# A change to a kernel

A Trainium2 kernel in raw Bass. Each change is traced through the code before it is run; then its result is given, and at the end why.

## The inputs

From the reference program:

~~~python
D_MODEL = 1024
BATCH = 1
SEQ = 512
DEPTH = 2
N_BRANCH = 4
BRANCH_WIDTH = 512
CONV_TAPS = 3
SC_WIDTH = BRANCH_WIDTH
NSA_HEADS = 8
NSA_KV_GROUPS = 2
NSA_HPG = NSA_HEADS // NSA_KV_GROUPS
NSA_HEAD_DIM = BRANCH_WIDTH // NSA_HEADS
CMP_BLOCK = 32
CMP_STRIDE = 16
SEL_BLOCK = 64
SEL_TOP_N = 16
SEL_Q_CHUNK = 32
WINDOW = 512
WIN_Q_BLOCK = 128
ROPE_THETA = 500000.0
ROPE_DIM = NSA_HEAD_DIM // 4
FORCE_SCORE = 1.0e4
RET_HEADS = 4
RET_HEAD_DIM = BRANCH_WIDTH // RET_HEADS
RET_CHUNK = 128
RET_THETA = 10000.0
POOL_WINDOWS = (2, 4, 8, 16)
POOL_GROUPS = 4
POOL_GROUP_DIM = BRANCH_WIDTH // POOL_GROUPS
D_FF = 2816
EPS = 1e-6
NEG_INF = -1e30
IN_SPLITS = (3 * SC_WIDTH, NSA_HEADS * NSA_HEAD_DIM, 3 * 2 * NSA_KV_GROUPS * NSA_HEAD_DIM, 3 * NSA_HEADS, 4 * BRANCH_WIDTH, BRANCH_WIDTH, N_BRANCH * D_MODEL)
D_IN = sum(IN_SPLITS)
kernel_name = 'hybrid_gated_parallel_mixer'
_drawn_inputs = setup_inputs
def setup_inputs(seed: int = 0) -> dict:
    key = jax.random.key(seed)
    ks = jax.random.split(key, 21)
    f32 = jnp.float32
    Dh = NSA_HEAD_DIM
    def nrm(k, shape, scale):
        return jax.random.normal(k, shape, f32) * scale
    def gain(k, shape):
        return 1.0 + 0.02 * jax.random.normal(k, shape, f32)
    return {
        'x': nrm(ks[0], (BATCH, SEQ, D_MODEL), 1.0),
        'norm1_g': gain(ks[1], (DEPTH, D_MODEL)),
        'w_in': nrm(ks[2], (DEPTH, D_MODEL, D_IN), D_MODEL ** -0.5),
        'b_gate': nrm(ks[3], (DEPTH, N_BRANCH * D_MODEL), 0.02),
        'sc_conv': nrm(ks[4], (DEPTH, CONV_TAPS, SC_WIDTH), CONV_TAPS ** -0.5),
        'cmp_pe': nrm(ks[5], (DEPTH, CMP_BLOCK, Dh), 0.1),
        'cmp_w1_k': nrm(ks[6], (DEPTH, CMP_BLOCK, Dh, Dh), (CMP_BLOCK * Dh) ** -0.5),
        'cmp_w2_k': nrm(ks[7], (DEPTH, Dh, Dh), Dh ** -0.5),
        'cmp_w1_v': nrm(ks[8], (DEPTH, CMP_BLOCK, Dh, Dh), (CMP_BLOCK * Dh) ** -0.5),
        'cmp_w2_v': nrm(ks[9], (DEPTH, Dh, Dh), Dh ** -0.5),
        'ret_gn_g': gain(ks[10], (DEPTH, BRANCH_WIDTH)),
        'pool_w': nrm(ks[11], (DEPTH, POOL_GROUPS, POOL_GROUP_DIM, POOL_GROUP_DIM), POOL_GROUP_DIM ** -0.5),
        'pool_scale': gain(ks[12], (DEPTH, BRANCH_WIDTH)),
        'w_branch': nrm(ks[13], (DEPTH, N_BRANCH, BRANCH_WIDTH, D_MODEL), BRANCH_WIDTH ** -0.5),
        'w_o': nrm(ks[14], (DEPTH, D_MODEL, D_MODEL), D_MODEL ** -0.5),
        'norm2_g': gain(ks[15], (DEPTH, D_MODEL)),
        'w_up': nrm(ks[16], (DEPTH, D_MODEL, 2 * D_FF), D_MODEL ** -0.5),
        'ffn_conv': nrm(ks[17], (DEPTH, CONV_TAPS, D_FF), CONV_TAPS ** -0.5),
        'w_down': nrm(ks[18], (DEPTH, D_FF, D_MODEL), D_FF ** -0.5),
        'final_norm_g': gain(ks[19], (D_MODEL,)),
    }
def setup_inputs(seed=0):
    import zlib
    import numpy as np
    out = dict(_drawn_inputs(seed))
    spreads = {}
    factors = {'b_gate': 7.152,
     'ret_gn_g': 7.104,
     'pool_scale': 4.795,
     'norm2_g': 2.95,
     'final_norm_g': 8.054,
     'cmp_pe': 5.866,
     'cmp_w1_k': 3.63,
     'cmp_w2_k': 3.745}
    for name, (base, spread) in spreads.items():
        noise = np.random.default_rng([zlib.crc32(name.encode()), seed]).standard_normal(out[name].shape)
        drawn = base * np.exp(spread * noise) if base else spread * noise
        out[name] = jnp.asarray(drawn.astype(out[name].dtype))
    for name, factor in factors.items():
        out[name] = (out[name] * factor).astype(out[name].dtype)
    return out
~~~

## The kernel

This version passes the check below. Parts that the changes do not touch are left out, as marked.

~~~python
import itertools
from contextlib import ExitStack
import numpy as np
import concourse.bass as bass
from concourse import mybir
F32 = mybir.dt.float32
F32R = mybir.dt.float32r
ALU = mybir.AluOpType
ACT = mybir.ActivationFunctionType
AX = mybir.AxisListType
P = 128
S = 512
D = 1024
DC = D // P
LAYERS = 2
BW = 512
BC = BW // P
FF = 2816
FC = FF // P
HEADS, KV_GROUPS, DH = 8, 2, 64
BLOCK, STRIDE = 32, 16
NCMP = (S - BLOCK) // STRIDE + 1
RH, RD = 4, 128
# ... lines 24 to 26 left out
QT = S // P
# ... lines 28 to 36 left out
DG = 3
GROUPS = D0 + DC * DG
# ... lines 39 to 66 left out
for _i, _n in enumerate(STEP_SLOT):
# ... lines 68 to 73 left out
    if 1 <= _i <= len(VISITS):
        SIDE[_n].append(("scale", _i - 1))
# ... lines 76 to 124 left out
for _slot in SIDE:
    for _e in _slot:
        if _e[0] in ("scores", "scale"):
# ... lines 128 to 130 left out
        if _e[0] in ("cmp_scores", "cmp_scale", "scale", "ret_end", "ret_state") or _e[0] == "conv" and _e[2] == 1:
# ... lines 132 to 145 left out
VEC, NVEC = _columns([("norm1", DC), ("norm2", DC), ("b_gate", 4 * DC), ("sc_conv", 3 * BC), ("ret_gn", BC),
                      ("pool_scale", BC), ("ffn_conv", 3 * FC), ("pe", BLOCK), ("w2k", DH), ("w2v", DH)])
CON, NCON = _columns([("ident", P), ("swap", P), ("ones", P), ("causal", S), ("cmp_mask", QT * NCMP), ("seen", 1),
                      ("eps", 1), ("cos_a", S), ("sin_a", S), ("cos_c", NCMP), ("sin_c", NCMP), ("cos_r", S),
                      ("sin_r", S), ("pool_fix", 16 * 4)])
def build(nc, xT, weights, vec, w1, pool_w, consts, decay, out):
    with ExitStack() as ctx:
        sem = lambda name: ctx.enter_context(nc.semaphore(name))
        KB = 1024
# ... lines 155 to 160 left out
        xg_hi = at("xg_hi", [P, DC, S], F32R, 16 * KB)
        xg_lo = at("xg_lo", [P, DC, S], F32R, 32 * KB)
# ... lines 163 to 200 left out
        R = W + 32 * KB
# ... lines 202 to 211 left out
        work = at("work", [P, 4, S], F32, R)
        rstd = at("rstd", [P, S], F32, R + 8 * KB)
        ssq = at("ssq", [P, S], F32, R + 10 * KB)
# ... lines 215 to 217 left out
        vc_ = at("vec", [P, NVEC], F32, R3)
# ... lines 219 to 235 left out
        pad_out = small[:, 144:146]
        def C(name, n, rows=P):
            return con[0:rows, CON[name]:CON[name] + n]
        def V(name, i=0, n=1):
            return vc_[:, VEC[name] + i:VEC[name] + i + n]
        ident, swap, ones = C("ident", P), C("swap", P), C("ones", P)
        bank = lambda name: ctx.enter_context(nc.psum_tensor(name, [P, S], F32))
        acc = [bank(f"acc{i}") for i in range(2)]
        s_bank = [bank(f"s{i}") for i in range(2)]
        t_bank = [bank(f"t{i}") for i in range(2)]
# ... lines 246 to 259 left out
        spread_ready = sem("spread_ready")
        vec_ready = sem("vec_ready")
# ... lines 262 to 269 left out
        xg_ready = sem("xg_ready")
        ssq_ready = sem("ssq_ready")
        sq_ready = sem("sq_ready")
        root_ready = sem("root_ready")
        inverse_ready = sem("inverse_ready")
        rstd_ready = sem("rstd_ready")
        ssq_zero = sem("ssq_zero")
        tanh_ready = sem("tanh_ready")
        mrg_ready = sem("mrg_ready")
        conv_ready = sem("conv_ready")
        silu_ready = sem("silu_ready")
        act_ready = sem("act_ready")
# ... lines 282 to 287 stand in the diff
            return L * len(S_USES) + S_USES.index(name) + 1
        def t_use(L, name):
            return L * len(T_USES) + T_USES.index(name) + 1
        def v_count(L, name):
            return L * len(V_MADE) + V_MADE.index(name) + 1
        def a_count(L, name):
            return L * len(A_MADE) + A_MADE.index(name) + 1
        def pv_count(L, name):
            return L * len(PV_MADE) + PV_MADE.index(name) + 1
        def s_of(name):
            return s_bank[S_USES.index(name) % 2]
        def t_of(name):
            return t_bank[T_USES.index(name) % 2]
# ... lines 301 to 308 left out
        def spread(a, dims):
            return bass.AP(a.tensor, a.offset, [list(a.ap[0]), *dims])
# ... lines 311 to 316 left out
        def _(sp):
            def load_group(g, slot):
                sp.dma_start(w_raw[:, slot, :],
                             weights[bass.ds(g, 1), :, :].rearrange("a p n -> (a p) n")).then_inc(raw_ready[slot], 16)
            def load_groups(L, first, last):
                with sp.Fori(0, (last - first) // RING) as t:
                    for k in range(RING):
                        g = L * GROUPS + t * RING + (first + k)
                        sp.wait_ge(lo_ready, 1 + 2 * (g - (RING - 1)))
                        load_group(g + 0, (first + k) % RING)
            load_group(0, 0)
            sp.dma_start(vc_[:, :], vec[0, :, :]).then_inc(vec_ready, 16)
            for c in range(DC):
                sp.dma_start(x[:, c, :], xT[:, c, :]).then_inc(x_in[c], 16)
            load_group(1, 1)
            squares = CON["causal"]
            sp.dma_start(con[:, 0:squares], consts[:, 0:squares]).then_inc(square_ready, 16)
            load_group(2, 2)
            sp.dma_start(con[:, squares:], consts[:, squares:]).then_inc(con_ready, 16)
            with sp.Fori(0, LAYERS) as L:
                sp.wait_ge(halves, 1 + L * (2 * GROUPS))
                for k in range(RING):
                    g = RING + k
                    sp.wait_ge(lo_ready, 1 + 2 * (L * GROUPS + (g - (RING - 1))))
                    load_group(L * GROUPS + g, g % RING)
                    if k == 2:
                        sp.dma_start(w2v[DH:P, :], vec[bass.ds(L, 1), 0:DH, VEC["w2v"]:VEC["w2v"] + DH].rearrange("a p n -> (a p) n")).then_inc(w2v_ready, 16)
                    if k < 2:
                        sp.dma_start((w1k, w1v)[k][:, :, :],
                                     w1[bass.ds(L * 2 + k, 1), :, :, :].rearrange("a p l n -> (a p) l n")).then_inc(w1_ready[k], 16)
                load_groups(L, 2 * RING, D0 + RING)
                sp.wait_ge(act_ready, 1 + L * FC + FC)
# ... lines 349 to 355 stand in the diff
        def _(pool):
            def low_half(g, slot):
                pool.wait_ge(hi_ready, g)
                for half in range(2):
                    part = slice(half * CH * P // 2, (half + 1) * CH * P // 2)
                    nc.gpsimd.tensor_tensor(w_lo[:, slot, part], w_raw[:, slot, part], w_hi[:, slot, part].bitcast(F32),
                                            ALU.subtract).then_inc(lo_ready, 1)
            pool.wait_ge(lo_ready, 1 + 4)
            low_half(RING, 2)
# ... lines 365 to 370 stand in the diff
                at_g = L * (2 * GROUPS) + 2 * g
                turns = L * (16 * GROUPS // RING) + 16 * ((g + 2) // RING + 1)
                if loop is not None:
                    at_g = at_g + loop * (2 * per)
                    turns = turns + loop * (16 * per // RING)
                slot = (g + 2) % RING
                act.wait_ge(halves, 1 + at_g)
                act.wait_ge(raw_ready[slot], turns)
                nc.scalar.activation(w_hi[:, slot, :], w_raw[:, slot, :], ACT.Copy).then_inc(hi_ready, 1)
            def root(use, L):
                act.wait_ge(s_done, s_use(L, use))
                act.wait_ge(con_ready, 16)
                nc.scalar.activation(root4, s_of(use)[:, 0:QT], ACT.Sqrt, bias=C("eps", 1),
                                     scale=1.0 / D).then_inc(root_ready, 1)
            def root_spread(use, L):
                act.wait_ge(s_done, s_use(L, use))
                nc.scalar.activation(rstd[:, :], s_of(use)[:, :], ACT.Copy).then_inc(rstd_ready, 1)
            def rotate_partners(L, name):
# ... lines 389 to 403 left out
                else:
                    act.wait_ge(acc_free, 1 + L * TILES + (A_GROUPS + B_TILES.index(name) + 2))
# ... lines 406 to 408 left out
                    act.dma_start(dst[0:64, :], src[64:128, :]).then_inc(rot_ready[i % 2], 16)
                    act.dma_start(dst[64:128, :], src[0:64, :]).then_inc(rot_ready[i % 2], 16)
            act.wait_ge(zero_made, 2)
            nc.scalar.activation(pad_out, pad_out, ACT.Sqrt)
            def first_high(g):
                act.wait_ge(raw_ready[g], 16)
                nc.scalar.activation(w_hi[:, g, :], w_raw[:, g, :], ACT.Copy).then_inc(hi_ready, 1)
            first_high(0)
            act.wait_ge(vec_ready, 16)
            for c in range(DC):
                act.wait_ge(x_in[c], 16)
# ... lines 420 to 432 stand in the diff
                        act.wait_ge(acc_free, 1 + L * TILES + g)
                        nc.scalar.activation((k_cmp[:, :], v_cmp[:, :], kT[:, 0, :], kT[:, 1, :])[g - 1], acc[(g - 1) % 2][:, :],
                                             ACT.Copy).then_inc(acc_free, 1)
                    if g == 3:
                        root_spread("spread1", L)
                    for name in ("k0", "k1", "q0", "q1", "q2", "q3"):
                        if A_AT[name] == g - 1:
                            rotate_partners(L, name)
                    if g == 7:
                        act.wait_ge(v_made, v_count(L, "arg"))
                        nc.scalar.activation(hid_a, hid_a, ACT.Tanh, scale=0.7978845608028654).then_inc(a_made, 1)
                    if g == 11:
                        act.wait_ge(acc_free, 1 + L * TILES + 12)
                        nc.scalar.activation(sc[:, 2, :], sc[:, 2, :], ACT.Tanh, scale=0.5).then_inc(a_made, 1)
                for b in range(B_GROUPS):
                    ahead(L, A_GROUPS + b)
                    if 0 < b and B_TILES[b - 1][0] in ("rq", "rk"):
                        rotate_partners(L, B_TILES[b - 1])
                    if b == 0:
                        act.wait_ge(v_made, v_count(L, "win_v"))
                        act.dma_start(rise, bass.AP(decay.tensor, decay.offset, [[0, P], [P * S, RH], [1, P]])).then_inc(dec_ready, 16)
                        act.dma_start(fall, decay.rearrange("h p n -> p h n")[:, :, P - 8:P]).then_inc(dec_ready, 16)
                    if b == 15:
                        act.wait_ge(acc_free, 1 + L * TILES + (A_GROUPS + 15))
                        act.dma_start(sc[:, 3, :].rearrange("p (g n) -> p g n", g=4),
                                      pool_w[bass.ds(L, 1), :, :, :].rearrange("a p g n -> (a p) g n")).then_inc(pool_w_ready, 16)
                    for n in range(4 * b, 4 * b + 4):
                        for e in SIDE[n]:
                            if e[0] == "cmp_scores":
                                act.wait_ge(v_made, v_count(L, e))
                                nc.scalar.activation(cmp_real, cmp_real, ACT.Exp,
                                                     scale=DH ** -0.5).then_inc(a_made, 1)
                            elif e[0] == "scores":
                                qi, _, js = VISITS[e[1]]
                                w = (qi + 1) * P
                                for g in range(KV_GROUPS):
                                    act.wait_ge(s_free, 1 + s_use(L, (*e, g)) + 1)
                                    for i in range(len(js)):
                                        part, c = pr_of(e[1], g)[:, i * w:(i + 1) * w], g * len(js) + i
                                        ins = nc.scalar.activation(part, part, ACT.Exp, bias=nmax[:, c:c + 1], scale=-1.0,
                                                                   accum_out=den[:, c:c + 1])
                                    ins.then_inc(a_made, 1)
                            elif e[0] == "scale":
# ... lines 476 to 478 left out
                                for g in range(KV_GROUPS):
                                    for i in range(len(js)):
                                        part, c = pr_of(e[1], g)[:, i * w:(i + 1) * w], g * len(js) + i
                                        ins = nc.scalar.activation(part, part, ACT.Copy, scale=scl[e[1] % 2][:, c:c + 1])
                                    ins.then_inc(a_made, 1)
                            elif e[0] == "attn_hi":
                                qi = e[1]
                                act.wait_ge(pv_done, pv_count(L, ("values", LAST_VISIT[qi], 1)))
                                nc.scalar.activation(y_hi[1][:, :, qi * P:(qi + 1) * P], o_bank[qi % 2][:, :].rearrange("p (j n) -> p j n", j=BC),
                                                     ACT.Copy).then_inc(a_made, 1)
                            elif e[0] == "ret_turn":
                                act.wait_ge(t_done, t_use(L, e))
                                act.wait_ge(dec_ready, L * 32 + 32)
                                nc.scalar.activation(rv[:, :, :], t_of(e)[:, :].rearrange("p (k n) -> p k n", k=QT), ACT.Copy,
                                                     scale=fall[:, e[1], 7:8]).then_inc(t_free, 1)
                            elif e[0] == "ret_keys":
                                act.wait_ge(t_done, t_use(L, e))
                                nc.scalar.activation(ret_k, t_of(e)[:, 0:3 * P].rearrange("p (c n) -> p c n", c=3), ACT.Copy).then_inc(t_free, 1)
                            elif e[0] == "ret_state":
                                act.wait_ge(s_done, s_use(L, e))
                                nc.scalar.activation(state, s_of(e)[:, 0:3 * P], ACT.Copy, scale=gamma[e[1]] ** P).then_inc(a_made, 1)
                            elif e[0] == "ret_hi":
                                act.wait_ge(v_made, v_count(L, ("ret_end", e[1])))
                                nc.scalar.activation(y_hi[2][:, e[1], :], pT[:, 0, :], ACT.Copy).then_inc(a_made, 1)
                            elif e[0] == "conv" and e[2] == 2:
                                act.wait_ge(v_made, v_count(L, ("conv", e[1], 1)))
                                nc.scalar.activation(y_hi[0][:, e[1], :], sc[:, 2, :], ACT.Copy).then_inc(a_made, 1)
                            elif e[0] == "ret_gate":
                                act.wait_ge(acc_free, 1 + L * TILES + (A_GROUPS + B_TILES.index(("rg", e[1])) + 2))
                                nc.scalar.activation(rg_t[:, :], rg[:, :], ACT.Tanh, scale=0.5).then_inc(a_made, 1)
                            elif e[0] == "ret_values":
                                act.wait_ge(pv_done, pv_count(L, e))
                                nc.scalar.activation(pT[:, 1, :], o_bank[e[1] % 2][:, :], ACT.Square).then_inc(a_made, 1)
                                nc.scalar.activation(pT[:, 0, :], o_bank[e[1] % 2][:, :], ACT.Copy).then_inc(o_free, 1)
                            elif e[0] == "ret_var":
                                act.wait_ge(s_done, s_use(L, e))
                                act.wait_ge(con_ready, 16)
                                nc.scalar.activation(ret_inv, s_of(e)[:, 0:QT], ACT.Sqrt, bias=C("eps", 1),
                                                     scale=1.0 / RD).then_inc(a_made, 1)
                with act.Fori(0, DC) as j:
                    for k in range(J_GROUPS):
                        ahead(L, J0 + k, j, J_GROUPS)
                        if 1 <= k <= 4:
# ... lines 522 to 524 left out
                            nc.scalar.activation(work[:, n, :], work[:, n, :], ACT.Tanh, scale=0.5,
                                                 bias=half_b[:, bass.ds(j + n * DC, 1)]).then_inc(tanh_ready, 1)
                for j in range(DC):
                    ahead(L, O0 + j)
                    if j:
                        act.wait_ge(acc_free, 1 + L * TILES + (TO0 + j + 1))
                        nc.scalar.activation(work[:, 2 + (j - 1) % 2, :], x[:, j - 1, :], ACT.Square).then_inc(sq_ready, 1)
                def up(i, g, loop=None):
                    for k in range(2):
                        if loop is None:
                            ahead(L, g + k)
                        else:
                            ahead(L, g + k, loop, 2 * 3)
                        if i is None and k == 0:
                            act.wait_ge(acc_free, 1 + L * TILES + (TO0 + DC + 1))
                            nc.scalar.activation(work[:, 2 + (DC - 1) % 2, :], x[:, DC - 1, :], ACT.Square).then_inc(sq_ready, 1)
# ... lines 541 to 543 left out
                        if k == 1:
                            act.wait_ge(conv_ready, L * FC + (1 if i is None else i + 1))
                            nc.scalar.activation(work[:, 2, :], work[:, 1, :], ACT.Tanh, scale=0.5).then_inc(silu_ready, 1)
                up(None, U0)
                with act.Fori(0, (FC - 1) // 3) as t:
                    for k in range(3):
                        up(t * 3 + (k + 1), U0 + 2 + 2 * k, t)
                with act.Fori(0, DC // 2) as t:
                    for k in range(2):
                        for m in range(DG):
                            ahead(L, D0 + DG * k + m, t, 2 * DG)
# ... lines 555 to 564 stand in the diff
            made = {"s": 0, "t": 0, "v": 0}
            class Chain:
                def __init__(self, s):
                    self.s, self.base, self.n = s, 0, 0
                def __call__(self, ins):
                    self.n += 1
                    ins.then_inc(self.s, 1)
                    dve.wait_ge(self.s, self.base + self.n)
                def turn(self, base, n):
                    self.base, self.n, self.per = base, 0, n
                def end(self):
                    assert self.n == self.per, (self.s, self.n)
            then = Chain(chain)
            def split_x(c, gain, x_c, hi, lo):
                then_ = current[0]
                then_(ve.tensor_scalar(hi, x_c, gain, None, ALU.mult))
                ve.scalar_tensor_tensor(out=lo, in0=x_c, scalar=gain, in1=hi.bitcast(F32),
                                        op0=ALU.mult, op1=ALU.subtract).then_inc(xg_ready, 1)
# ... lines 583 to 587 left out
            ve.memset(rstd[:, 0:P], 0.0).then_inc(zero_made, 1)
            ve.memset(small[:, :], 0.0).then_inc(zero_made, 1)
            dve.wait_ge(vec_ready, 16)
            def first_low(g):
                dve.wait_ge(hi_ready, g + 1)
                for half in range(2):
                    part = slice(half * CH * P // 2, (half + 1) * CH * P // 2)
                    ve.tensor_tensor(w_lo[:, g, part], w_raw[:, g, part], w_hi[:, g, part].bitcast(F32),
                                     ALU.subtract).then_inc(lo_ready, 1)
            first_low(0)
            for c in range(DC):
                dve.wait_ge(x_hi_ready, c + 1)
                ve.scalar_tensor_tensor(out=xg_lo[:, c, :], in0=x[:, c, :], scalar=V("norm1", c), in1=xg_hi[:, c, :].bitcast(F32),
                                        op0=ALU.mult, op1=ALU.subtract).then_inc(xg_ready, 1)
            first_low(1)
            for c in range(DC):
                dve.wait_ge(sq_ready, c + 1)
                if c == 0:
                    ve.tensor_copy(ssq[:, :], first_sq[:, 0, :]).then_inc(ssq_ready, 1)
                else:
                    dve.wait_ge(ssq_ready, c)
                    ve.tensor_tensor(ssq[:, :], ssq[:, :], first_sq[:, c, :], ALU.add).then_inc(ssq_ready, 1)
            CHAIN0 = then.n
            SSQ0 = DC
            with dve.Fori(0, LAYERS) as L:
                then.turn(CHAIN0 + L * CHAIN_LAYER, CHAIN_LAYER)
                current[0] = then
                def take(T, out, in1=None, op=ALU.mult, count=None):
                    dve.wait_ge(halves, 1 + L * (2 * GROUPS) + 2 * (T + 1))
                    ve.tensor_tensor(out, acc[T % 2][0:out.shape[0], :], rstd[0:out.shape[0], :], op).then_inc(acc_free, 1)
# ... lines 618 to 620 left out
                def s_end(ins, name, wait=False):
                    made["s"] += 1
                    assert S_USES.index(name) + 1 == made["s"], name
# ... lines 624 to 628 left out
                def t_end(ins, name):
                    made["t"] += 1
                    assert T_USES.index(name) + 1 == made["t"], name
                    ins.then_inc(t_free, 1)
                def v_end(ins, name, wait=False):
                    made["v"] += 1
                    assert V_MADE.index(name) + 1 == made["v"], name
# ... lines 636 to 638 left out
                def inverse_root(n):
                    use, spread_ = f"sumsq{n + 1}", f"spread{n + 1}"
# ... lines 641 to 667 left out
                def windows(src, dst, name):
                    view = src.rearrange("p (m h l q) -> p q h m l", h=STRIDE // 4, l=2, q=2)
                    pe_ = V("pe", 0, BLOCK).rearrange("p (a h l q) -> p q a h l", a=2, l=2, q=2)
# ... lines 671 to 693 left out
                dve.wait_ge(vec_ready, L * 16 + 16)
                then(ve.tensor_scalar(half_b, V("b_gate", 0, 4 * DC), 0.5, None, ALU.mult))
# ... lines 696 to 701 left out
                then(ve.tensor_tensor(k_cmp[:, :], k_cmp[:, :], rstd[:, :], ALU.mult))
                windows(k_cmp[:, :], win_k, "win_k")
                then(ve.tensor_tensor(v_cmp[:, :], v_cmp[:, :], rstd[:, :], ALU.mult))
                for i in range(KV_GROUPS):
                    dve.wait_ge(acc_free, 1 + L * TILES + (i + 4))
                    v_end(ve.tensor_tensor(kT[:, i, :], kT[:, i, :], rstd[:, :], ALU.mult), f"k{i}_scaled", wait=True)
# ... lines 708 to 741 left out
                v_end(ve.scalar_tensor_tensor(out=center[:, :], in0=ones, scalar=-1.0 / RD, in1=ident, op0=ALU.mult, op1=ALU.add), "center")
                dve.wait_ge(halves, 1 + L * (2 * GROUPS) + 24)
# ... lines 744 to 755 left out
                def cmp_scores(e):
# ... lines 757 to 762 left out
                    v_end(ve.tensor_tensor(cmp_real, cmp_real, c_max.unsqueeze(2).to_broadcast([P, HEADS, NCMP]),
                                           ALU.subtract), e)
# ... lines 765 to 785 left out
                def scale(e):
# ... lines 787 to 802 left out
                def attn_lo(e):
                    qi = e[1]
                    src = o_bank[qi % 2][:, :].rearrange("p (j n) -> p j n", j=BC)
                    hi, lo = (y[1][:, :, qi * P:(qi + 1) * P] for y in (y_hi, y_lo))
                    dve.wait_ge(a_made, a_count(L, ("attn_hi", qi)))
                    ve.tensor_tensor(lo, src, hi.bitcast(F32), ALU.subtract).then_inc(o_free, 1)
# ... lines 809 to 813 left out
                def ret_mask(e):
                    then(ve.tensor_scalar(mask, C("causal", S)[:, S - P:S], -1.0, 1.0, ALU.mult, ALU.min))
                    then(ve.tensor_tensor(mask, mask, ident, ALU.add))
# ... lines 817 to 839 left out
                def ret_end(e):
# ... lines 841 to 844 left out
                    s_end(ve.scalar_tensor_tensor(out=o, in0=o, scalar=V("ret_gn", h), in1=s_of(("ret_spread", h))[:, :],
                                                  op0=ALU.mult, op1=ALU.mult), ("ret_spread", h), wait=True)
                    v_end(ve.scalar_tensor_tensor(out=o, in0=o, scalar=0.5, in1=rg[:, :], op0=ALU.mult, op1=ALU.mult), e, wait=True)
                def ret_split(e):
                    dve.wait_ge(a_made, a_count(L, ("ret_hi", e[1])))
                    then(ve.tensor_tensor(y_lo[2][:, e[1], :], pT[:, 0, :], y_hi[2][:, e[1], :].bitcast(F32), ALU.subtract))
                def pool(e):
                    g = e[1]
                    s_wait(e)
                    sc_ = V("pool_scale", g)
                    hi, lo = y_hi[3][:, g, :], y_lo[3][:, g, :]
                    then(ve.tensor_scalar(hi, s_of(e)[:, :], sc_, None, ALU.mult))
                    s_end(ve.scalar_tensor_tensor(out=lo, in0=s_of(e)[:, :], scalar=sc_, in1=hi.bitcast(F32),
                                                  op0=ALU.mult, op1=ALU.subtract), e)
                def conv(e):
                    j, part = e[1], e[2]
                    t, y, b = sc[:, 1, :], sc[:, 2, :], sc[:, 3, :]
                    tap = lambda k: V("sc_conv", 3 * j + k)
                    hi, lo = y_hi[0][:, j, :], y_lo[0][:, j, :]
# ... lines 864 to 873 left out
                    elif part == 2:
                        if j == B_TILES[-1][1]:
                            then(ve.tensor_copy(hi, y))
                    else:
                        if j != B_TILES[-1][1]:
                            dve.wait_ge(a_made, a_count(L, ("conv", j, 2)))
                        then(ve.tensor_tensor(lo, y, hi.bitcast(F32), ALU.subtract))
                def mean(e):
# ... lines 882 to 888 left out
                    if part == 3:
# ... lines 890 to 892 left out
                        v_end(ve.scalar_tensor_tensor(out=pooled[g], in0=src, scalar=1.0 / n, in1=u, op0=ALU.mult, op1=ALU.subtract),
                              ("u", g), wait=True)
                steps = {"gate": gate, "cmp_keys": cmp_keys, "cmp_scores": cmp_scores, "scores": scores, "turn": turn, "attn_lo": attn_lo,
                         "cmp_turn": cmp_turn, "cmp_scale": cmp_scale, "scale": scale, "ret_scores": ret_scores, "ret_mask": ret_mask,
# ... lines 897 to 911 left out
                v_end(ve.memset(ssq[:, :], 0.0), "branches")
                with dve.Fori(0, DC) as j:
# ... lines 914 to 916 left out
                    for n in range(4):
                        dve.wait_ge(halves, 1 + L * (2 * GROUPS) + j * (2 * J_GROUPS) + (2 * J0 + 2 * (n + 1)))
                        ve.tensor_tensor(work[:, n, :], acc[n % 2][:, :], rstd[:, :], ALU.mult).then_inc(acc_free, 1)
                        dve.wait_ge(acc_free, 1 + L * TILES + j * 8 + (TJ0 + n + 2))
                    for n in range(4):
                        dve.wait_ge(tanh_ready, L * (4 * DC) + j * 4 + (n + 1))
                        dve.wait_ge(halves, 1 + L * (2 * GROUPS) + j * (2 * J_GROUPS) + (2 * J0 + 8 + (n + 1)))
                        ve.scalar_tensor_tensor(out=work[:, n, :], in0=work[:, n, :], scalar=1.0, in1=acc[n % 2][:, :],
                                                op0=ALU.add, op1=ALU.mult).then_inc(acc_free, 1)
                        dve.wait_ge(acc_free, 1 + L * TILES + j * 8 + (TJ0 + 4 + n + 2))
                        if n:
                            cj(ve.tensor_tensor(work[:, 0, :], work[:, 0, :], work[:, n, :], ALU.add))
                    hi, lo = mrg_hi[:, bass.ds(j, 1), :], mrg_lo[:, bass.ds(j, 1), :]
                    src = work[:, 0:1, :]
                    alone(dve)
                    cj(ve.tensor_copy(hi, src))
                    ve.tensor_tensor(lo, src, hi.bitcast(F32), ALU.subtract).then_inc(mrg_ready, 1)
                    cj.end()
                def add_square(buf, value, c):
                    dve.wait_ge(sq_ready, value)
                    dve.wait_ge(ssq_ready, value - 1)
                    ve.tensor_tensor(ssq[:, :], ssq[:, :], work[:, buf, :], ALU.add).then_inc(ssq_ready, 1)
                dve.wait_ge(v_made, v_count(L, "branches"))
                for j in range(DC):
                    T = TO0 + j
                    dve.wait_ge(halves, 1 + L * (2 * GROUPS) + 2 * (O0 + j + 1))
# ... lines 943 to 945 left out
                    split_x(j, V("norm2", j), x[:, j, :], xg_hi[:, j, :], xg_lo[:, j, :])
                    if j:
                        add_square(2 + (j - 1) % 2, L * 16 + (SSQ0 + j), j)
                add_square(2 + (DC - 1) % 2, L * 16 + (SSQ0 + DC), DC)
                def up(i, T_gate, cf, halves_gate, acc_gate):
                    u, c, t, v = (work[:, k, :] for k in range(4))
                    tap = lambda k: (V("ffn_conv", 3 * i + k) if isinstance(i, int)
                                     else vc_[:, bass.ds(i * 3 + (VEC["ffn_conv"] + k), 1)])
                    dve.wait_ge(act_ready, 1 + L * FC + i)
                    dve.wait_ge(halves, 1 + halves_gate)
                    ve.tensor_tensor(u, acc[0][:, :], rstd[:, :], ALU.mult).then_inc(acc_free, 1)
# ... lines 957 to 964 left out
                    ve.tensor_tensor(v, acc[1][:, :], rstd[:, :], ALU.mult).then_inc(acc_free, 1)
                    dve.wait_ge(acc_free, 1 + acc_gate + 1)
                    cf(ve.tensor_tensor(t, t, v, ALU.mult))
                    if isinstance(i, int):
                        hi, lo, t3 = act_hi[:, i, :], act_lo[:, i, :], t
                    else:
                        hi, lo, t3 = act_hi[:, bass.ds(i, 1), :], act_lo[:, bass.ds(i, 1), :], work[:, 2:3, :]
                    alone(dve)
                    cf(ve.tensor_copy(hi, t3))
                    ve.tensor_tensor(lo, t3, hi.bitcast(F32), ALU.subtract).then_inc(act_ready, 1)
                inverse_root(1)
                assert made == {"s": len(S_USES), "t": len(T_USES), "v": len(V_MADE)}
                up(0, TU0, then, L * (2 * GROUPS) + 2 * (U0 + 1), L * TILES + (TU0 + 2))
                then.end()
                alone(dve)
                with dve.Fori(0, (FC - 1) // 3) as t:
                    cf = Chain(chain_f)
                    cf.turn((L * ((FC - 1) // 3) + t) * CHAIN_F, CHAIN_F)
                    for k in range(3):
                        i = t * 3 + (k + 1)
                        up(i, None, cf, L * (2 * GROUPS) + t * 12 + (2 * U0 + 4 * (k + 1) + 2),
                           L * TILES + t * 6 + (TU0 + 2 * (k + 1) + 2))
                    cf.end()
                dve.wait_ge(vec_ready, L * 16 + 32)
                dve.wait_ge(act_ready, 1 + L * FC + FC)
                ve.memset(ssq[:, :], 0.0).then_inc(ssq_zero, 1)
                dve.wait_ge(ssq_zero, L + 1)
                alone(dve)
                with dve.Fori(0, DC // 2) as t:
                    cd = Chain(chain_d)
                    cd.turn((L * (DC // 2) + t) * CHAIN_D, CHAIN_D)
                    current[0] = cd
                    for k in range(2):
                        c = t * 2 + k
                        x_c = x[:, bass.ds(c, 1), :]
                        a3 = acc[k][:, :].unsqueeze(1)
                        dve.wait_ge(halves, 1 + L * (2 * GROUPS) + t * (4 * DG) + (2 * D0 + 2 * DG * (k + 1)))
# ... lines 1002 to 1015 stand in the diff
        def _(pe):
            mm = nc.tensor.matmul
            used = {"s": 0, "t": 0}
            pe.sem_inc(halves, 1)
            pe.wait_ge(zero_made, 1)
            for _ in range(14):
                mm(acc[1][:, 0:P], rstd[:, 0:P], rstd[:, 0:P], start=True, stop=True)
            def product(tile, slot, chunk, right_hi, right_lo, first, last):
                w_h, w_l = (w[:, slot, chunk * P:(chunk + 1) * P] for w in (w_hi, w_lo))
                mm(tile, w_h, right_hi, start=first, stop=False)
                mm(tile, w_h, right_lo, start=False, stop=False)
                return mm(tile, w_l, right_hi, start=False, stop=last)
            with pe.Fori(0, LAYERS) as L:
                used.update(s=0, t=0)
                def group_here(g, loop=None, per=0):
                    v = L * GROUPS + (g + 1)
# ... lines 1032 to 1035 left out
                def second_half(g, loop=None, per=0):
                    v = L * GROUPS + (g + 1)
# ... lines 1038 to 1045 left out
                def quarter(g, q, tile, wait=False, loop=None, per=0, done=1):
                    if q == 2:
                        second_half(g, loop, per)
                    for c in (2 * q, 2 * q + 1):
                        if wait:
                            pe.wait_ge(xg_ready, L * 16 + (c + 1 + wait - 1))
                        ins = product(tile[:, :], g % RING, c, xg_hi[:, c, :], xg_lo[:, c, :], c == 0, c == CH - 1)
# ... lines 1053 to 1059 left out
                def s_begin(name):
                    used["s"] += 1
                    assert S_USES.index(name) + 1 == used["s"], name
                    pe.wait_ge(s_free, 1 + L * len(S_USES) + S_USES.index(name))
                    return s_of(name)
                def t_begin(name):
                    used["t"] += 1
                    assert T_USES.index(name) + 1 == used["t"], name
                    pe.wait_ge(t_free, 1 + L * len(T_USES) + T_USES.index(name))
# ... lines 1069 to 1071 left out
                def sum_squares(use, value):
                    pe.wait_ge(ssq_ready, value)
                    b = s_begin(use)
                    pe.wait_ge(square_ready, 16)
                    for t in range(QT):
                        ins = mm(b[:, t:t + 1], ssq[:, t * P:(t + 1) * P], ones[:, 0:1], start=True, stop=True)
                    ins.then_inc(s_done, 1)
                def spread_root(use, value):
# ... lines 1080 to 1082 left out
                    for t in range(QT):
                        ins = nc.tensor.transpose(b[:, t * P:(t + 1) * P], spread(root4[:, t:t + 1], [[0, P]]), ident)
# ... lines 1085 to 1088 left out
                def compress():
# ... lines 1090 to 1094 left out
                    for l in range(BLOCK // 2):
                        for b, rows, w1_, win in ((banks[0], slice(0, DH), w1k, win_k), (banks[1], slice(DH, P), w1v, win_v)):
                            ins = mm(b[rows, 0:KV_GROUPS * NCMP], w1_[:, l, :], window(win, l), start=(l == 0), stop=(l == BLOCK // 2 - 1))
                            if l == BLOCK // 2 - 1:
                                ins.then_inc(s_done, 1)
                def turn4(name, src):
                    b = t_begin(name)
                    last_wait()
                    for k in range(QT):
                        ins = nc.tensor.transpose(b[:, k * P:(k + 1) * P], src[:, k * P:(k + 1) * P], ident)
                    ins.then_inc(t_done, 1)
                for g, name in enumerate(A_TILES):
# ... lines 1107 to 1116 left out
                    if g == 8:
# ... lines 1118 to 1121 left out
                        for i in range(KV_GROUPS):
                            ins = mm(b[DH * i:DH * i + DH, 0:NCMP], V("w2k", 0, DH)[0:DH, :], hid[0:DH, i * NCMP:(i + 1) * NCMP],
# ... lines 1124 to 1127 left out
                        for i in range(KV_GROUPS):
                            for j in range(4):
                                ins = mm(b[32 * j:32 * j + NCMP, DH * i:DH * i + DH], hid[DH:P, i * NCMP:(i + 1) * NCMP],
                                         w2v[DH:P, :], start=True, stop=True)
                        ins.then_inc(s_done, 1)
                    if g == 9:
# ... lines 1134 to 1136 left out
                        mm(b[:, 0:NCMP], swap, kc[:, 0:NCMP], start=True, stop=True).then_inc(s_done, 1)
# ... lines 1138 to 1141 left out
                def gate(e):
# ... lines 1143 to 1145 left out
                    for k in range(QT):
                        ins = nc.tensor.transpose(b[:, k * P:k * P + 32], sc[0:32, 2, k * P:(k + 1) * P], ident[0:32, 0:32])
                    ins.then_inc(s_done, 1)
                def cmp_keys(e):
# ... lines 1150 to 1154 left out
                    for j in range(4):
                        for g in range(KV_GROUPS):
                            r = slice(64 * g, 64 * g + 64)
                            ins = mm(banks[g][32 * j:32 * j + 32, :], kc[r, :], qT[r, j, :], start=True, stop=True)
                            if j == 3:
                                ins.then_inc(s_done, 1)
                def cmp_scores(e):
# ... lines 1162 to 1166 left out
                    for g in range(KV_GROUPS):
                        ins = nc.tensor.transpose(b[:, g * P:(g + 1) * P], cmp_s[:, g, qi * P:(qi + 1) * P], ident)
                    ins.then_inc(s_done, 1)
                def scores(e):
# ... lines 1171 to 1174 left out
                    for i, j in enumerate(js):
                        for g in range(KV_GROUPS):
                            r = slice(64 * g, 64 * g + 64)
                            ins = mm(banks[g][:, i * w:(i + 1) * w], qT[r, j, qi * P:(qi + 1) * P], kT[r, br, 0:w], start=True, stop=True)
                            if j == js[-1]:
                                ins.then_inc(s_done, 1)
                def turn(e):
                    qi, _, js = VISITS[e[1]]
                    for g in range(KV_GROUPS):
                        pe.wait_ge(a_made, a_count(L, ("scale", e[1], g)))
                        b = t_begin((*e, g))
                        last_wait()
                        for k in range((qi + 1) * len(js)):
                            ins = nc.tensor.transpose(b[:, k * P:(k + 1) * P], pr_of(e[1], g)[:, k * P:(k + 1) * P], ident)
                        ins.then_inc(t_done, 1)
                def values(e):
# ... lines 1191 to 1196 left out
                    for i, j in enumerate(js):
# ... lines 1198 to 1200 left out
                        for k, (v, p) in enumerate(products):
                            for half in range(2):
                                d = slice(DH * half, DH * half + DH)
                                ins = mm(o_bank[qi % 2][d, j * P:(j + 1) * P], v[:, d], p[:, half, :],
                                         start=(br == 0 and k == 0 and (len(js) == 1 or i == 0)), stop=(br == 1 and k == qi + 1),
                                         skip_group_check=True)
                                if j == js[-1] and k == len(products) - 1:
                                    ins.then_inc(pv_done, 1)
                def cmp_turn(e):
# ... lines 1210 to 1212 left out
                    for g in range(KV_GROUPS):
                        ins = nc.tensor.transpose(b[:, g * P:(g + 1) * P], cmp_p[:, 4 * g:4 * g + 4, :].rearrange("p h n -> p (h n)"), ident)
                    ins.then_inc(t_done, 1)
                def ret_turn(e):
                    pe.wait_ge(acc_free, 1 + L * TILES + (A_GROUPS + B_TILES.index(("rv", e[1])) + 2))
# ... lines 1218 to 1221 left out
                    for k in range(QT):
                        ins = mm(b[:, k * P:(k + 1) * P], rv_T[:, k * P:(k + 1) * P], center[:, :], start=True, stop=True)
                    ins.then_inc(t_done, 1)
                def ret_keys(e):
# ... lines 1226 to 1228 left out
                    for c in range(QT - 1):
                        ins = nc.tensor.transpose(b[:, c * P:(c + 1) * P], rk[:, e[1] % 2, c * P:(c + 1) * P], ident)
                    ins.then_inc(t_done, 1)
                def ret_scores(e):
# ... lines 1233 to 1235 left out
                    for c in range(QT):
                        part = slice(c * P, (c + 1) * P)
                        ins = mm(b[:, part], rk[:, h % 2, part], rq[:, h % 2, part], start=True, stop=True)
                    ins.then_inc(s_done, 1)
                def ret_state(e):
# ... lines 1241 to 1243 left out
                    for c in range(QT - 1):
                        ins = mm(b[:, c * P:(c + 1) * P], ret_k[:, c, :], rv[:, c, :], start=True, stop=True)
                    ins.then_inc(s_done, 1)
                def ret_values(e):
# ... lines 1248 to 1253 left out
                    for c in range(QT):
                        part = slice(c * P, (c + 1) * P)
                        mm(o[:, part], rv[:, c, :], pr[:, 0, part], start=(c == 0), stop=(c == 0), skip_group_check=True)
                    for c in range(1, QT):
                        part = slice(c * P, (c + 1) * P)
                        ins = mm(o[:, part], state[:, (c - 1) * P:c * P], rq[:, h % 2, part], start=False, stop=True, skip_group_check=True)
                    ins.then_inc(pv_done, 1)
                def ret_var(e):
# ... lines 1262 to 1264 left out
                    for t in range(QT):
                        ins = mm(b[:, t:t + 1], pT[:, 1, t * P:(t + 1) * P], ones[:, 0:1], start=True, stop=True)
                    ins.then_inc(s_done, 1)
                def ret_spread(e):
# ... lines 1269 to 1271 left out
                    for t in range(QT):
                        ins = nc.tensor.transpose(b[:, t * P:(t + 1) * P], spread(ret_inv[:, t:t + 1], [[0, P]]), ident)
                    ins.then_inc(s_done, 1)
                def pool(e):
# ... lines 1276 to 1281 left out
                    mm(b[:, :], sc[:, 3, g * P:(g + 1) * P], pooled[g], start=True, stop=True).then_inc(s_done, 1)
# ... lines 1283 to 1335 left out
                with pe.Fori(0, DC // 2) as t:
                    for k in range(2):
                        tile_free(TD0 + k, t, 2)
                        for c in range(FC):
                            g = D0 + DG * k + c // CH
                            if c % CH == 0:
                                group_here(g, t, 2 * DG)
                            if c % CH == CH // 2:
                                second_half(g, t, 2 * DG)
                            if c == 0:
                                pe.wait_ge(act_ready, 1 + L * FC + (FC - 1))
                            if c == FC - 1:
                                pe.wait_ge(act_ready, 1 + L * FC + FC)
# ... lines 1349 to 1358 stand in the diff
                ins = nc.tensor.transpose(s_bank[1][:, t * P:(t + 1) * P], spread(rstd[:, t:t + 1], [[0, P]]), ident)
            ins.then_inc(spread_ready, 1)
CHAIN_LAYER, CHAIN_J, CHAIN_F, CHAIN_D = 175, 4, 15, 2
def _constants():
    con = np.zeros((P, NCON), np.float32)
    def put(name, a):
        con[0:a.shape[0], CON[name]:CON[name] + a.shape[1]] = a
    put("ident", np.eye(P, dtype=np.float32))
    swap = np.zeros((P, P), np.float32)
    for o in (0, 64):
        for i in range(8):
            swap[o + i, o + 8 + i] = swap[o + 8 + i, o + i] = 1
    put("swap", swap)
    put("ones", np.ones((P, P), np.float32))
    p, f = np.arange(P)[:, None], np.arange(S)[None, :]
    put("causal", np.where(f - (S - P) > p, NEG, 0).astype(np.float32))
# ... lines 1375 to 1384 left out
    for suffix, pos in (("a", np.arange(S)), ("c", ends)):
        c, s = angles(500000.0, 8, pos)
        cos, sin = np.ones((P, len(pos)), np.float32), np.zeros((P, len(pos)), np.float32)
# ... lines 1388 to 1404 left out
def _weights(w_in, w_branch, w_o, w_up, w_down):
# ... lines 1406 to 1426 left out
    return np.stack([*a, *b, *js, *_tiles(w_o), *ups, *downs]).reshape(GROUPS, P, CH * P)
def kernel(**inputs):
# ... lines 1429 to 1432 left out
    groups = [_weights(*(i[k][l] for k in ("w_in", "w_branch", "w_o", "w_up", "w_down"))) for l in range(LAYERS)]
# ... lines 1434 to 1438 left out
    vec = np.zeros((LAYERS + 1, P, NVEC), np.float32)
    for l in range(LAYERS):
        parts = {"norm1": cols(i["norm1_g"][l], DC), "norm2": cols(i["norm2_g"][l], DC), "b_gate": cols(i["b_gate"][l], 4 * DC),
# ... lines 1442 to 1444 left out
        for name, a in parts.items():
            vec[l, 0:a.shape[0], VEC[name]:VEC[name] + a.shape[1]] = a
    vec[LAYERS, :, 0:DC] = cols(i["final_norm_g"], DC)
    arrays["vec"] = vec
    arrays["w1"] = np.stack([pairs(i[k][l]) for l in range(LAYERS) for k in ("cmp_w1_k", "cmp_w1_v")])
# ... lines 1450 to 1458 left out
~~~

## The check

Each version is built for the chip and then run in the instruction-level simulator with its race detector on. The run must end, and the outputs must be finite and agree with the reference within bounds. A version can fail by a data race, a semaphore race, a deadlock, NaN or inf, wrong values, a read of memory that it has not written, or a refusal by the build. The simulator fills memory that was never written with NaN and refuses most reads of bytes that still belong to an earlier tile.

## Change 1, to the kernel above

~~~diff
--- before.py
+++ after.py
@@ -282,6 +282,9 @@
         y_ready = sem("y_ready")
         stored = sem("stored")
         passed = sem("passed")
+        late_ready = sem("late_ready")
+        late_done = sem("late_done")
+        LATE = (3, 7)
         chain = sem("chain")
         chain_j, chain_f, chain_d = sem("chain_j"), sem("chain_f"), sem("chain_d")
         def s_use(L, name):
@@ -349,7 +352,10 @@
                 sp.dma_start(vc_[:, :], vec[bass.ds(L + 1, 1), :, :].rearrange("a p n -> (a p) n")).then_inc(vec_ready, 16)
                 load_groups(L, D0 + RING, GROUPS + RING)
             for c in range(DC):
-                sp.wait_ge(y_ready, c + 1)
+                if c in LATE:
+                    sp.wait_ge(late_done, LATE.index(c) + 1)
+                else:
+                    sp.wait_ge(y_ready, len([k for k in range(c + 1) if k not in LATE]))
                 sp.dma_start(out[:, c, :], x[:, c, :]).then_inc(stored, 16)
             sp.wait_ge(stored, 16 * DC)
         @block.gpsimd
@@ -365,6 +371,9 @@
             with pool.Fori(0, LAYERS * GROUPS // RING - 1) as t:
                 for k in range(RING):
                     low_half(t * RING + (RING + k + 1), k)
+            pool.wait_ge(late_ready, len(LATE) + 1)
+            for c in LATE:
+                nc.gpsimd.tensor_tensor(x[:, c, :], x[:, c, :], ssq[:, :], ALU.mult).then_inc(late_done, 1)
         @block.scalar
         def _(act):
             def ahead(L, g, loop=None, per=0):
@@ -420,13 +429,10 @@
                 nc.scalar.activation(xg_hi[:, c, :], x[:, c, :], ACT.Copy, scale=V("norm1", c)).then_inc(x_hi_ready, 1)
             first_high(1)
             for c in range(DC):
-                if c == 2:
-                    first_high(2)
                 nc.scalar.activation(first_sq[:, c, :], x[:, c, :], ACT.Square).then_inc(sq_ready, 1)
             with act.Fori(0, LAYERS) as L:
                 for g in range(A_GROUPS):
-                    if g:
-                        ahead(L, g)
+                    ahead(L, g)
                     if g == 3:
                         root("sumsq1", L)
                     if 1 <= g <= 4:
@@ -555,10 +561,16 @@
                         act.wait_ge(acc_free, 1 + L * TILES + t * 2 + (TD0 + k + 2))
                         act.wait_ge(con_ready, 16)
                         nc.scalar.activation(work[:, 2 + k, :], x[:, bass.ds(t * 2 + k, 1), :], ACT.Square).then_inc(sq_ready, 1)
-                ahead(L, GROUPS)
+            nc.scalar.activation(pad_out, pad_out, ACT.Sqrt)
             act.wait_ge(s_done, LAYERS * len(S_USES) + 1)
             nc.scalar.activation(rstd[:, 0:QT], s_bank[0][:, 0:QT], ACT.Sqrt, bias=C("eps", 1),
                                  scale=1.0 / D).then_inc(root_ready, 1)
+            act.wait_ge(vec_ready, 16 * (LAYERS + 1))
+            act.wait_ge(xg_ready, LAYERS * 16 + DC)
+            for c in LATE:
+                nc.scalar.activation(x[:, c, :], x[:, c, :], ACT.Copy, scale=V("norm1", c)).then_inc(late_ready, 1)
+            act.wait_ge(spread_ready, 1)
+            nc.scalar.activation(ssq[:, :], s_bank[1][:, :], ACT.Copy).then_inc(late_ready, 1)
         @block.vector
         def _(dve):
             ve = nc.vector
@@ -1002,14 +1014,14 @@
                         ve.scalar_tensor_tensor(out=x_c, in0=a3, scalar=0.5, in1=x_c,
                                                 op0=ALU.mult, op1=ALU.add).then_inc(acc_free, 1)
                         dve.wait_ge(acc_free, 1 + L * TILES + t * 2 + (TD0 + k + 2))
-                        add_square(2 + k, L * 16 + t * 2 + (SSQ0 + DC + k + 1), None)
                         split_x(c, vc_[:, bass.ds(c + VEC["norm1"], 1)], x_c,
                                 xg_hi[:, bass.ds(c, 1), :], xg_lo[:, bass.ds(c, 1), :])
+                        add_square(2 + k, L * 16 + t * 2 + (SSQ0 + DC + k + 1), None)
                     cd.end()
             dve.wait_ge(root_ready, 2 * LAYERS + 1)
             ve.reciprocal(rstd[:, 0:QT], rstd[:, 0:QT]).then_inc(mean_ready, 1)
             dve.wait_ge(spread_ready, 1)
-            for c in range(DC):
+            for c in (c for c in range(DC) if c not in LATE):
                 ve.scalar_tensor_tensor(out=x[:, c, :], in0=x[:, c, :], scalar=V("norm1", c), in1=s_bank[1][:, :],
                                         op0=ALU.mult, op1=ALU.mult).then_inc(y_ready, 1)
         @block.tensor
@@ -1349,10 +1361,13 @@
                             ins = product(acc[k][:, :], g % RING, c % CH, act_hi[:, c, :], act_lo[:, c, :], c == 0, c == FC - 1)
                             if c % 4 == 3 or c == FC - 1:
                                 ins.then_inc(halves, 1)
-            pe.wait_ge(ssq_ready, LAYERS * 16 + DC)
             pe.wait_ge(s_free, 1 + LAYERS * len(S_USES))
+            pe.wait_ge(ssq_ready, LAYERS * 16 + DC - 1)
             for t in range(QT):
-                ins = mm(s_bank[0][:, t:t + 1], ssq[:, t * P:(t + 1) * P], ones[:, 0:1], start=True, stop=True)
+                mm(s_bank[0][:, t:t + 1], ssq[:, t * P:(t + 1) * P], ones[:, 0:1], start=(t == 0), stop=False, skip_group_check=True)
+            pe.wait_ge(sq_ready, LAYERS * 16 + DC)
+            for t in range(QT):
+                ins = mm(s_bank[0][:, t:t + 1], work[:, 3, t * P:(t + 1) * P], ones[:, 0:1], start=False, stop=True, skip_group_check=True)
             ins.then_inc(s_done, 1)
             pe.wait_ge(mean_ready, 1)
             for t in range(QT):
~~~

### Trace

1. Hunks in order.
 - New semaphores `late_ready` and `late_done`, and `LATE = (3, 7)`.
 - SP output stores wait on `late_done` for chunks 3 and 7, and on a recounted `y_ready` otherwise.
 - GpSimd tail: wait `late_ready` 3, then `x[:, c, :] *= ssq` for 3 and 7.
 - ACT start: `first_high(2)` removed, and `ahead(L, g)` now also runs for g = 0.
 - ACT tail: `ahead(L, GROUPS)` removed; a Sqrt on `pad_out`, scaling of x chunks 3 and 7, and a copy of `s_bank[1]` into `ssq` added.
 - DVE down loop: `split_x` now precedes `add_square`. The final DVE loop skips 3 and 7.
 - PE tail: `ssq_ready` wait lowered by one. The sum of squares accumulates `ssq` and then `work[:, 3]` in `s_bank[0]`.

2. Weight ring. The initial loads of groups 0, 1, 2 into slots 0, 1, 2, with `low_half(RING, 2)`, give RING = 3. For L = 0, `ahead(0, 0)` waits `halves` 1 (PE supplies it by `pe.sem_inc(halves, 1)`) and `raw_ready[2]` at 16*((0+2)//3+1) = 16, then writes slot 2. That is the removed `first_high(2)`. For L = 1, `ahead(1, 0)` waits `halves` 1+2*GROUPS and turns 16*GROUPS/3+16. The removed `ahead(0, GROUPS)` had exactly those numbers. Nothing stood between the two positions except the loop edge.

3. Does anything miss the high half that `ahead(1, GROUPS)` used to make? New `hi_ready` total: 2 + 2*GROUPS. The Pool loop's last argument is 3*(2*GROUPS/3 - 2) + 3 + 3 = 2*GROUPS, a value that is reached. SP's last load needs `lo_ready` 1+2*(2*GROUPS+2-2) = 4*GROUPS+1. DVE gives 4 and Pool 2 for each group 2..2*GROUPS-1, making 4*GROUPS, plus the offset of one whose increment is in an unprinted line. That demand is unchanged, so the ring closes.

4. SP stores. For c = 0, 1, 2 the `y_ready` value is 1, 2, 3; c = 3 waits `late_done` 1; c = 4, 5, 6 wait 4, 5, 6; c = 7 waits `late_done` 2. DVE makes six `y_ready` increments and Pool makes two on `late_done`. No wait asks for too much.

5. GpSimd operands. `x` and `ssq` are both SBUF, so no PSUM access occurs on that engine. `late_ready` gets two increments from the scaled chunks and one from the `ssq` copy, total 3 = `len(LATE) + 1`. Each input is written before Pool reads it.

6. ACT scaling of x. `vec_ready` reaches 16 + 2*16 = 48 = 16*(LAYERS+1), so the final norm gains are in `V("norm1", c)`. `xg_ready` reaches 8 + 2*16 = 40, the awaited number, after the last `split_x` read of x. DVE's later loop touches neither chunk 3 nor chunk 7. The `pad_out` Sqrt acts on a zeroed pair that the start already used the same way, and later PE-supplied waits separate the two.

7. DVE order in the down loop. `split_x` makes one chain increment per k, so CHAIN_D = 2 still holds. For L = 1, t = 3, k = 1, `add_square(3, 16 + 6 + 18, None)` has value 40: it waits `sq_ready` 40 and `ssq_ready` 39, then does `ve.tensor_tensor(ssq[:, :], ssq[:, :], work[:, buf, :], ALU.add)`. This last addition was not removed.

8. PE tail numbers. PE now waits `pe.wait_ge(ssq_ready, LAYERS * 16 + DC - 1)` = 39, then four matmuls read all of `ssq`. Value 39 means the sum holds chunks 0 to 6. The second four add `work[:, 3]`, the square of chunk 7, so the intended total is right. Can DVE's add number 40 rewrite `ssq` while PE reads it? DVE's conditions are `ssq_ready` 39 (its own), `sq_ready` 40 (ACT's square, which follows DVE's own `acc_free`), and the `halves` of the last tile. PE posts that last `halves` on the product before the tail, so it says nothing about the tail's reads. PE's first increment after reading `ssq` is `s_done`, and DVE only feels its effect through `root_ready`, awaited after the add. No edge runs from the four reads to the write, in either direction.

9. Could the DVE work between close this? The moved `split_x` only delays the add, and a delay is not an order. If PE is late, it can read `ssq` with chunk 7 already in and count it twice. So a read on PE and a write on DVE of the same SBUF bytes are unordered: a data race.

10. Accumulation in `s_bank[0]`. `start=(t == 0)` clears the bank's bits once. Columns 1, 2, 3 find clear bits and overwrite; the second four find set bits and add. This matches the Trainium skill's PSUM page. `work[:, 3, :]` is written by ACT's `2 + k` with k = 1, ordered by `sq_ready` 40, and nobody rewrites it.

11. After `spread_ready` 1. ACT runs `activation(ssq[:, :], s_bank[1][:, :], ACT.Copy)`, and DVE, released by the same `spread_ready` 1, reads `s_bank[1]` in six `scalar_tensor_tensor` calls. Nothing orders the two engines. The Trainium skill's PSUM page states that ScalarE reading with VectorE reading one bank and quadrant at once raises `PSUM_COLLISION`. That makes a second unordered pair, a bank conflict on all 128 partitions. The ACT write of `ssq` itself is safe after DVE's add, because `mean_ready` follows the add on DVE and leads PE to `spread_ready`.

12. Weighing. No hang, illegal operand or unwritten read shows in the printed lines. The `ssq` pair, PE reading at 39 while DVE writes towards 40, is met first and lacks an order on every schedule. The `s_bank[1]` pair comes next and is the same kind of fault. Values would probably come out right under typical timing, so the forecast is that the race detector stops it as a data race.

Verdict before the run: it fails with a data race (chance of passing: 5 in 100).

### Result

The version failed with a data race.

~~~text
RaceCondition: Single-core race (core 0)
WRITE(ssq_98) without proper synchronization with prior op READ(ssq_98) which is PE instruction #9197, but this WRITE is only synchronized with PE instructions through #9196.
Prior Instruction I-8531 :  PE Matmult wait:S[ssq_ready]>=39 out=[dt.float32@s0_set:[[512, 128], [1, 1]]] in=[dt.float32@con_99_set+256:[[3196, 128], [1, 1]], dt.float32@ssq_98_set:[[512, 128], [1, 128]]] start_tensor_calc=True stop_tensor_calc=False tile_size=(128, 128) tile_position=(0, 0) 
Current Instruction I-4361 : DVE TensorTensor wait:S[ssq_ready]>=R[DVE_tmp_4322] out=[dt.float32@ssq_98_set:[[512, 128], [1, 512]]] in=[dt.float32@ssq_98_set:[[512, 128], [1, 512]], dt.float32@work_96_set+1536:[[2048, 128], [1, 512]]] op=AluOpType.add  update:S[ssq_ready]++1
~~~

## Trying a fix

Steps 8 and 9 found this: PE Matmult I-8531 reads `ssq` after `ssq_ready` 39, and DVE TensorTensor I-4361 writes it, synchronized only through PE #9196, not #9197. A repair can release the last add from the four reads. Step 11's `s_bank[1]` pair also needs order.

~~~diff
--- before.py
+++ after.py
@@ -285,4 +285,5 @@
         late_ready = sem("late_ready")
         late_done = sem("late_done")
+        ssq_read = sem("ssq_read")
         LATE = (3, 7)
         chain = sem("chain")
@@ -1017,4 +1018,5 @@
                         split_x(c, vc_[:, bass.ds(c + VEC["norm1"], 1)], x_c,
                                 xg_hi[:, bass.ds(c, 1), :], xg_lo[:, bass.ds(c, 1), :])
+                        dve.wait_ge(ssq_read, L * DC + t * 2 + (k + 1))
                         add_square(2 + k, L * 16 + t * 2 + (SSQ0 + DC + k + 1), None)
                     cd.end()
@@ -1022,4 +1024,5 @@
             ve.reciprocal(rstd[:, 0:QT], rstd[:, 0:QT]).then_inc(mean_ready, 1)
             dve.wait_ge(spread_ready, 1)
+            dve.wait_ge(late_ready, len(LATE) + 1)
             for c in (c for c in range(DC) if c not in LATE):
                 ve.scalar_tensor_tensor(out=x[:, c, :], in0=x[:, c, :], scalar=V("norm1", c), in1=s_bank[1][:, :],
@@ -1030,4 +1033,5 @@
             used = {"s": 0, "t": 0}
             pe.sem_inc(halves, 1)
+            pe.sem_inc(ssq_read, LAYERS * DC - 1)
             pe.wait_ge(zero_made, 1)
             for _ in range(14):
@@ -1365,5 +1369,6 @@
             pe.wait_ge(ssq_ready, LAYERS * 16 + DC - 1)
             for t in range(QT):
-                mm(s_bank[0][:, t:t + 1], ssq[:, t * P:(t + 1) * P], ones[:, 0:1], start=(t == 0), stop=False, skip_group_check=True)
+                ins = mm(s_bank[0][:, t:t + 1], ssq[:, t * P:(t + 1) * P], ones[:, 0:1], start=(t == 0), stop=False, skip_group_check=True)
+            ins.then_inc(ssq_read, 1)
             pe.wait_ge(sq_ready, LAYERS * 16 + DC)
             for t in range(QT):
~~~

PE starts `ssq_read` at 15, so the first fifteen down-loop adds pass; the sixteenth needs 16, posted by the fourth read. PE needs only `ssq_ready` 39 for those reads, so no cycle arises. `late_ready` 3 puts ACT's copy before DVE's reads of `s_bank[1]`. Remaining risks are the increment of 15 in `sem_inc`, one more semaphore and register expression, and a fault hidden behind the first. A pass is likely. Chance of passing: 83 in 100.

The patched version passed the check.

The pass confirms that `ssq_read` orders the four reads before the last add; it was not run on a chip. It cures the race and keeps the split sum. Nothing in the printed tail reads what the last add writes: PE takes chunk 7 from `work[:, 3, :]`, and the next write of `ssq` is ACT's copy.

DVE's six calls now start only after ACT's copy of `s_bank[1]`, a hunk no run tested alone.

"PE needs only `ssq_ready` 39" is false: PE also waits `s_free` at `1 + LAYERS * len(S_USES)`. There is still no cycle, because DVE's counted uses of the `s` banks (`S_USES`) are all asserted made before its down loop, so that count owes nothing to the last add.

## Why change 1 failed

The rule comes from the message and the code: a write must be ordered after the completion of another engine's earlier read, for instance by a wait on it directly or through other engines. Before the change PE waited for the increment that the final add itself makes, so that add was over before PE's reads, and DVE writes `ssq` no more after it.

A chip would be harmed on some timings (not run): the Trainium skill's architecture page says engines run in parallel and synchronize only through semaphores.

The trace in hindsight. The trace's forecast was right. Step 8 decided it and holds; step 9 gave the harm, chunk 7 counted twice.

Step 3 rested on a left-out line for the initial `lo_ready` increment. Step 12's "Values would probably come out right under typical timing" is a guess, not run, and it sits badly with step 11, since colliding reads of a PSUM bank can return wrong data. Step 12 is also wrong to call the `s_bank[1]` pair the same kind of fault: both sides only read, so it is a bank collision and not a data race.

Step 11's second fault is named by no message. The patched version orders that pair through `late_ready`, but its pass does not show that the check would have stopped the pair. The results settle the `ssq` doubt only.

To carry over. When a reader's wait on a running sum is lowered by one so that the last term can be added elsewhere, check whether the last in-place add still runs, and whether it waits for that reader.
